# A change to a kernel

A Trainium2 kernel in raw Bass. Each change is traced through the code before it is run; then its result is given, and at the end why.

## The inputs

From the reference program:

~~~python
D_MODEL = 1024
BATCH = 1
SEQ = 256
DEPTH = 2
GRID_W = 64
N_BRANCH = 4
BRANCH_W = 256
HEAD_DIM = 64
ATT_HEADS = 4
ATT_KV_HEADS = 2
ATT_BLOCK = 128
ROPE_THETA = 10000.0
QK_EPS = 1e-6
RW_HEADS = 4
RW_DECAY_LORA = 64
RW_A_LORA = 64
RW_G_LORA = 128
RW_GN_EPS = 64e-5
RW_SIZES = (BRANCH_W, BRANCH_W, BRANCH_W, RW_DECAY_LORA, RW_DECAY_LORA, RW_A_LORA, RW_G_LORA)
RW_COLS = sum(RW_SIZES)
S5_GROUP = 16
S5_GROUPS = BRANCH_W // S5_GROUP
S5_STATE = 64
ML_HEADS = 4
ML_CHUNK = 64
ML_CONV_W = 5
IN_SIZES = (ATT_HEADS * HEAD_DIM, ATT_KV_HEADS * HEAD_DIM, ATT_KV_HEADS * HEAD_DIM, RW_COLS, BRANCH_W,
            2 * BRANCH_W, BRANCH_W, 2 * ML_HEADS, 2 * ML_HEADS, BRANCH_W)
IN_COLS = sum(IN_SIZES)
D_FF = 2816
N_EXPERTS = 8
TOP_K = 2
D_FF_EXPERT = 3584
N_DENSE = (DEPTH + 1) // 2
N_MOE = DEPTH // 2
ALPHA = (2 * DEPTH) ** 0.25
BETA = (8 * DEPTH) ** -0.25
LN_EPS = 1e-5
kernel_name = 'hybrid_gated_parallel_encoder'
~~~

## The kernel

This version passes the check below. Parts that the changes do not touch are left out, as marked.

~~~python
from contextlib import ExitStack
import numpy as np
import concourse.bass as bass
from concourse import mybir
from concourse.alu_op_type import AluOpType as ALU
F32 = mybir.dt.float32
I32 = mybir.dt.int32
U32 = mybir.dt.uint32
ACT = mybir.ActivationFunctionType
AX = mybir.AxisListType.X
P = 128
T = 256
TT = T // P
D = 1024
KT = D // P
DEPTH = 2
W = 256
NBR = 4
HD = 64
# ... lines 20 to 22 left out
NE = 8
DFE = 3584
S5T = 8
ALPHA = (2 * DEPTH) ** 0.25
CAP = 96
RING = 4
EX_RING = 7
# ... lines 30 to 38 left out
EX_STEPS = DFE // P
STRIP = 64
# ... lines 41 to 43 left out
PV = {}
# ... lines 45 to 49 left out
PM = {}
# ... lines 51 to 54 left out
CO = {}
# ... lines 56 to 59 left out
NCO = sum(n for _, n in CO.values())
def constants():
    c = np.zeros((P, NCO), np.float32)
    def put(name, a):
        at, n = CO[name]
# ... lines 65 to 112 left out
def encoder(nc, A):
    with ExitStack() as ctx:
        def sb(name, shape, dt=F32):
            return ctx.enter_context(nc.sbuf_tensor(name, shape, dt))
        def sem(name):
            return ctx.enter_context(nc.semaphore(name))
        banks = [ctx.enter_context(nc.psum_tensor(f"bank{i}", [P, 512], F32)) for i in range(8)]
        RB = 6
        ring = sb("ring", [P, RING, UNIT])
        x_tok = sb("x_tok", [P, TT, D])
        xT = sb("xT", [P, KT, T])
        brT = sb("brT", [P, NBR, 2, T])
        cst = sb("cst", [P, NCO])
# ... lines 126 to 131 left out
        ln_cols = sb("ln_cols", [P, 2 * DEPTH, 2, KT])
        gate_more = sb("gate_more", [P, 2 * 512])
        n_pass = sb("n_pass", [P, 1], I32)
        ro_idx = sb("ro_idx", [P, TT, 8], U32)
        ARENA = 19328
        arena = sb("arena", [P, ARENA])
        def area(at, *shape):
            n = int(np.prod(shape))
            assert at + n <= ARENA, (at, shape)
            v = arena[:, at:at + n]
            if len(shape) == 1:
                return v
            names = "abcde"[:len(shape)]
            return v.rearrange(f"p ({' '.join(names)}) -> p {' '.join(names)}", **dict(zip(names, shape)))
        def C(name, k=0, n=None):
            at, m = CO[name]
            return cst[:, at + k:at + (m if n is None else k + n)]
        def V(name, k=0, n=1):
            at, _ = PV[name]
            return pv[:, at + k:at + k + n]
        def M(name, k=0, n=None):
            at, m = PM[name]
            return pm[:, at + k:at + (m if n is None else k + n)]
        ident = C("ident")
        EPS6, EPSG, EPSL, HALFPI = (C("eps", k, 1) for k in range(4))
        S = {n: sem(n) for n in (
            "bank_filled", "act_freed", "dve_freed", "act_step", "dve_step", "pool_step", "x_loaded", "ident_loaded", "cst_loaded", "par_loaded", "par2_loaded",
            "lnp_loaded", "ln_cols_loaded", "xT_ready", "xT_ready_dve", "p_ready", "pads_zeroed", "unit_used", "stored",
            "at_qg", "at_sq", "at_rs", "at_qr", "at_v", "at_max", "at_exp", "at_p", "at_pT", "at_done",
            "rw_params", "rw_scaled", "rw_shift", "rw_th", "rw_tg", "rw_sg", "rw_ta", "rw_tw", "rw_gate", "rw_kk",
            "rw_sq", "rw_ss", "rw_bonus", "rw_V", "rw_cum", "rw_exp", "rw_feat", "rw_tok", "rw_M", "rw_CT", "rw_P",
            "rw_X", "rw_XT", "rw_Z", "rw_U", "rw_Y", "rw_S", "rw_yc", "rw_ysq", "rw_rs", "rw_done",
            "s5_par", "s5_mag", "s5_c", "s5_bu", "s5_fr", "s5_cos", "s5_sin", "s5_prod", "s5_prod2", "s5_z", "s5_read", "s5_poly", "s5_th", "s5_g",
            "s5_glu", "s5_done",
            "ml_conv", "ml_tanh", "ml_qk", "ml_f", "ml_ln", "ml_rows", "ml_col", "ml_v", "ml_S", "ml_D", "ml_E",
            "ml_W", "ml_em", "ml_h", "ml_done", "ml_o",
# ... lines 168 to 174 stand in the diff
        def inc(ins, name):
            issued[name] = issued.get(name, 0) + 1
            return ins.then_inc(S[name], 1)
        def stepper(eng, own):
            def step(ins, name=None, hold=True):
                name = name or own
# ... lines 181 to 188 left out
        def add_unit(key, src, shape):
# ... lines 190 to 192 left out
            dst = slot(u)[:, 0:n].rearrange(f"p ({' '.join(names)}) -> p {' '.join(names)}",
                                            **dict(zip(names, shape)))
            units[key] = u
            stream.append((key, src, dst))
        first_ff = {}
        for L in range(DEPTH):
            for k, (j, n) in enumerate(IN_UNITS):
                add_unit(("in", L, k), A["w_in"][L, j:j + n].rearrange("n p c -> p n c"), (n, D))
            for br, k in MERGE_UNITS:
                if k < 4:
                    add_unit(("gate", L, br, k),
                             A["w_gate"][L, 8 * br + 2 * k:8 * br + 2 * k + 2].rearrange("n p c -> p n c"), (2, D))
                else:
                    add_unit(("branch", L, br), A["w_branch"][L, br], (2, D))
            for k in range(4):
                add_unit(("out", L, k), A["w_out"][L, k], (2, D))
# ... lines 209 to 220 left out
        used_before = {}
        block = ctx.enter_context(nc.Block())
        at_qg, at_sq, at_rs = area(0, 3, T), area(768, 3, T), area(1536, 3, T)
        at_t, at_qr = area(2304, 3, T), area(3072, 3, T)
        at_v = area(3840, TT, P)
        at_p, at_pT = area(4096, 4, TT, T), area(6144, 4, TT, T)
# ... lines 227 to 255 left out
        ml_vt = area(6400, TT, 4, HD + 1)
        ml_S = area(7000, 2, 2, T)
        ml_E, ml_D, ml_W = area(8024, 2, 2, T), area(9048, 2, 2, T), area(10072, 2, 2, T)
        ml_h, ml_so, ml_dn = area(11096, TT, W), area(11608, 2, T), area(12120, 8)
        mg_t = area(18816, 512)
        merged = x_tok.rearrange("p a d -> p (a d)").rearrange("p (k t) -> p k t", k=KT)
# ... lines 262 to 264 left out
            if br % 2:
                return gate_old[:, k, :]
            if k < 2:
                return gate_more[:, k * 512:(k + 1) * 512]
            return gate_old[:, k + 2, :] if br else gate_rw[:, k - 2, :]
        extra = [area(UNIT * k, UNIT) for k in range(EX_RING - RING)]
# ... lines 271 to 281 stand in the diff
            return C("resid", P * doubled, P)
        XT_READY = ("xT_ready", "xT_ready_dve")
        def wait_xT(eng, call, g):
            eng.wait_ge(S[XT_READY[g % 2]], 2 * call + g // 2 + 1)
        FILL_GATES = {1: (1, 2), 3: (1, 3)}
# ... lines 287 to 293 stand in the diff
                ex_slot.append(extra[m])
                ex_loaded.append((extra_loaded[m], 0))
            else:
                u = first_ff[1] + m - len(extra)
                ex_slot.append(slot(u))
                ex_loaded.append((slot_loaded[u % RING], slot_uses(u) - 1))
        @block.tensor
        def _(pe):
            def open_bank(name, release):
# ... lines 303 to 308 left out
                return banks[n % RB]
# ... lines 310 to 314 left out
            def transposed_x(call, ready):
                b = []
                for tt in range(TT):
                    ready(tt)
                    for g in range(4):
                        if tt == 0:
                            b.append(open_bank(("xT", call, g), XT_READY[g % 2]))
                        for k in range(2):
                            last = nc.tensor.transpose(b[g][:, k * T + tt * P:k * T + (tt + 1) * P],
                                                       x_tok[:, tt, (2 * g + k) * P:(2 * g + k + 1) * P], ident)
                        if tt == TT - 1:
                            fill(last)
            def residual(bank, tt, hf, doubled):
                for q in range(4):
                    last = mm(bank[:, q * P:(q + 1) * P], xT[:, 4 * hf + q, tt * P:(tt + 1) * P], resid(doubled),
                              start=(q == 0), stop=False, skip_group_check=True)
                return last
            def project(L):
                j = 0
                for k, (j0, n) in enumerate(IN_UNITS):
                    w = unit_wait(pe, ("in", L, k))
                    for i in range(n):
                        if j % 2 == 0:
                            b = open_bank(("in", L, j // 2), "p_ready")
                        for kt in range(KT):
                            if j == 0 and kt % 2 == 0:
                                wait_xT(pe, 2 * L, kt // 2)
                            last = mm(b[:, (j % 2) * T:(j % 2 + 1) * T], w[:, i, kt * P:(kt + 1) * P], xT[:, kt, :],
                                      start=(kt == 0), stop=(kt == KT - 1))
# ... lines 344 to 533 left out
            def s5(L):
# ... lines 535 to 544 left out
                for d in range(2):
                    for half in range(2):
# ... lines 547 to 553 left out
                        for k in range(4):
                            for i in range(4):
                                col = (0, 1, 2, 2)[k]
                                last = mm(banks[6 + half][32 * i:32 * i + 32, 0:T],
                                          s5_cc[:, col, (d * S5T + half * 4 + i) * 32:(d * S5T + half * 4 + i + 1) * 32],
                                          s5_pr[k][:, i, :], start=(d == 0 and k == 0), stop=(d == 1 and k == 3),
                                          skip_group_check=True)
# ... lines 561 to 645 left out
            def out_projection(L):
# ... lines 647 to 650 left out
                for u in range(4):
                    w = unit_wait(pe, ("out", L, u))
                    for c in range(2):
                        kt = 2 * u + c
                        for k in range(4):
                            last = mm(b[k][:, :], merged[:, kt, (k // 2) * P:(k // 2 + 1) * P],
                                      w[:, c, (k % 2) * 512:(k % 2 + 1) * 512], start=False, stop=(kt == KT - 1),
                                      skip_group_check=True)
# ... lines 659 to 666 left out
            def h_products(w, bank, call=None):
                for g in range(2):
                    for kt in range(KT):
                        if call is not None and g == 0 and kt % 2 == 0:
                            wait_xT(pe, call, kt // 2)
                        last = mm(bank[:, g * T:(g + 1) * T], w[:, (g * KT + kt) * P:(g * KT + kt + 1) * P],
                                  xT[:, kt, :], start=(kt == 0), stop=(kt == KT - 1))
                last.then_inc(S["h_filled"], 1)
            def dense():
# ... lines 676 to 679 left out
                used_before["dense"] = issued["unit_used"]
                def hidden(s, i, first=True):
                    pe.wait_ge(slot_loaded[i], 16 * (u0 // RING + 1) + (s - i) * 4)
                    if not first:
                        pe.wait_ge(S["h_ready"], s - 1)
                    h_products(ring[:, i, :], banks[i % 2], None if i or not first else 1)
                def down(s, i, last_step=False):
                    pe.wait_ge(S["h_ready"], s + 1)
                    for k in range(4):
                        last = mm(banks[2 + k][:, :], ff_h[:, i, (k // 2) * P:(k // 2 + 1) * P],
                                  ring[:, i, 2 * D + (k % 2) * 512:2 * D + (k % 2 + 1) * 512],
                                  start=False, stop=last_step, skip_group_check=True)
                    last.then_inc(S["unit_used"], 1)
                hidden(0, 0)
                hidden(1, 1)
                for k in range(4):
                    residual(banks[2 + k], k // 2, k % 2, False)
                down(0, 0)
                with pe.Fori(0, FF_STEPS - 2, 4) as s:
                    for i in range(4):
                        hidden(s + i + 2, (i + 2) % 4, first=False)
                        down(s + i + 1, (i + 1) % 4)
                down(FF_STEPS - 1, (FF_STEPS - 1) % 4, True)
                issued["unit_used"] += FF_STEPS
            def router():
                b = open_bank(("route",), "ro_logits")
                for kt in range(KT):
                    if kt % 2 == 0:
                        wait_xT(pe, 3, kt // 2)
                    last = mm(b[0:NE, 0:T], M("router", kt * NE, NE), xT[:, kt, :], start=(kt == 0), stop=(kt == KT - 1))
# ... lines 710 to 712 left out
                for tt in range(TT):
                    last = nc.tensor.transpose(b[:, tt * NE:(tt + 1) * NE], logitsT[0:NE, tt * P:(tt + 1) * P],
                                               ident[0:NE, 0:NE])
                fill(last)
                pe.wait_ge(S["ro_done"], 1)
                b = open_bank(("rank",), "dve_freed")
                mm(b[:, 0:NE], C("before"), ro[:, 0, 0:NE], start=True, stop=True)
                mm(b[:, NE:2 * NE], C("ones"), ro[:, 0, 0:NE], start=True, stop=False)
                mm(b[:, NE:2 * NE], C("before"), ro[:, 0, NE:2 * NE], start=False, stop=True)
                mm(b[:, 2 * NE:3 * NE], C("ones"), ro[:, 0, 0:NE], start=True, stop=False)
                fill(mm(b[:, 2 * NE:3 * NE], C("ones"), ro[:, 0, NE:2 * NE], start=False, stop=True))
# ... lines 724 to 791 stand in the diff
                    for kt in range(KT):
                        for c in range(0, P, STRIP):
                            at = (g * KT + kt) * P + c
                            last = mm(bank[c:c + STRIP, g * CAP:(g + 1) * CAP], w[:, at:at + STRIP], rhs[:, kt, :],
                                      start=(kt == 0), stop=(kt == KT - 1), skip_group_check=True)
                last.then_inc(S["h_filled"], 1)
            pe.wait_ge(S["ident_loaded"], 16)
            transposed_x(0, lambda tt: pe.wait_ge(S["x_loaded"], 32))
            for L in range(DEPTH):
# ... lines 801 to 814 left out
                else:
                    router()
                    experts()
        def bank_of(eng, key):
            n = job_at[key]
            eng.wait_ge(S["bank_filled"], n + 1)
            return banks[n % RB]
        def two(b):
            return b[:, :].rearrange("p (a b) -> p a b", a=2)
        def flat(a):
            return a.rearrange("p a b -> p (a b)")
        @block.scalar
        def _(act):
            step = stepper(act, "act_step")
            f = nc.scalar.activation
            def read_xT(call):
                for g in (0, 2):
                    b = bank_of(act, ("xT", call, g))
                    if call == 0:
                        ins = nc.scalar.copy(xT[:, 2 * g:2 * g + 2, :], two(b))
                    else:
                        for k in range(2):
                            kt = 2 * g + k
                            ins = f(xT[:, kt, :], two(b)[:, k, :], ACT.Identity, scale=ln_cols[:, call - 1, 0, kt:kt + 1],
                                    bias=ln_cols[:, call - 1, 1, kt:kt + 1])
# ... lines 840 to 858 left out
            def attention(L):
# ... lines 860 to 869 left out
                for n in range(4):
                    b = bank_of(act, ("score", L, n))
                    act.wait_ge(S["at_max"], 4 * L + n + 1)
                    for tt in range(TT):
                        ins = f(at_p[:, n, tt, :], two(b)[:, tt, :], ACT.Exp, bias=small[:, 4 * n + tt:4 * n + tt + 1],
                                scale=HD ** -0.5, accum_out=small[:, 4 * n + 2 + tt:4 * n + 3 + tt])
# ... lines 876 to 963 left out
            def s5(L):
                act.wait_ge(S["rw_done"], L + 1)
                for i in range(S5T):
                    b = bank_of(act, ("bu", L, i))
                    step(nc.scalar.copy(s5_bu[:, i, :, :], two(b)), "s5_bu", hold=False)
                for n in range(4):
# ... lines 970 to 974 left out
                    step(f(flat(s5_cos), flat(s5_rn), ACT.Sin, scale=-6.2831850, bias=HALFPI), "s5_cos", hold=False)
                    step(f(flat(s5_sin), flat(s5_fr), ACT.Sin, scale=6.2831850), "s5_sin")
# ... lines 977 to 979 left out
                step(f(flat(s5_g), flat(s5_g), ACT.Tanh, scale=0.7978845608028654), "s5_th")
# ... lines 981 to 983 left out
                for k in range(2):
                    ins = f(s5_u[:, k, :], two(b)[:, k, :], ACT.Tanh, scale=0.25, bias=small[:, 56 + k:57 + k])
                step(ins, "s5_glu")
            def mlstm(L):
                step(f(ml_so, proj[:, MO0:MO0 + 2, 2:2 + T], ACT.Tanh, scale=0.5), "ml_o")
                b = bank_of(act, ("mlv", L))
                for tt in range(TT):
                    ins = nc.scalar.copy(ml_vt[:, tt, :, 0:HD],
                                         b[:, tt * W:(tt + 1) * W].rearrange("p (h c) -> p h c", h=4))
                step(ins, "ml_v", hold=False)
                for h in range(4):
# ... lines 995 to 999 left out
                    step(f(ml_S[:, h % 2, :, :], two(b), ACT.Copy, scale=1.0 / 32), "ml_S", hold=False)
# ... lines 1001 to 1003 left out
            def norm(k, scale):
                act.wait_ge(S["ln_sum"], TT * (k + 1))
                step(f(ln_rstd, ln_mv[:, :, 1], ACT.Ln, scale=scale * scale, bias=EPSL))
                step(f(ln_rstd, ln_rstd, ACT.Exp, scale=-0.5, bias=C("eps", 5 if scale == 0.5 else 6, 1)), "ln_rs")
            def gate_hidden(s, i, n, bank, first=False, before=0):
                act.wait_ge(S["h_filled"], before + (s + 1))
                if not first:
                    act.wait_ge(S["h_ready"], before + (s - 1))
                f(ff_sl[:, i % 2, 0:n], bank[:, 0:n], ACT.Silu).then_inc(S["h_silu"], 1)
            def dense():
                for s in range(2):
                    gate_hidden(s, s, T, banks[s], first=True)
                with act.Fori(2, FF_STEPS, 2) as s:
# ... lines 1017 to 1023 stand in the diff
                with act.Fori(0, passes) as ps:
# ... lines 1025 to 1034 stand in the diff
            act.dma_start(pm[:, :], A["pm"][0]).then_inc(S["par_loaded"], 16)
            read_xT(0)
            for L in range(DEPTH):
                act.wait_ge(S[("par_loaded", "par2_loaded")[L]], 32)
                project(L)
                if L == 0:
                    act.wait_ge(S["cst_loaded"], 16)
# ... lines 1042 to 1047 left out
                norm(2 * L, 0.5)
                read_xT(2 * L + 1)
                if L == 0:
                    dense()
                    norm(1, 1.0)
                    read_xT(2)
                else:
                    act.wait_ge(S["ro_diff"], 1)
                    step(f(ro[:, 4, 0:2], ro[:, 4, 0:2], ACT.Exp), "ro_exp")
                    experts()
                    norm(3, 1.0)
        @block.vector
        def _(dve):
            step = stepper(dve, "dve_step")
            tt_, ts, stt, cp = (nc.vector.tensor_tensor, nc.vector.tensor_scalar, nc.vector.scalar_tensor_tensor,
                                nc.vector.tensor_copy)
            DIR2 = lambda a: a.rearrange("p (d q) t -> p d q t", d=2)
            def attention(L):
# ... lines 1066 to 1069 left out
                for n, (a, m) in enumerate(((0, 2), (2, 1))):
                    b = bank_of(dve, ("rot", L, n))
                    step(tt_(at_t[:, a:a + m, :], b[:, 0:m * T].rearrange("p (a b) -> p a b", a=m),
                             bc(C("sin"), 1, m), ALU.mult), "dve_freed")
                step(tt_(at_qr, at_qg, bc(C("cos"), 1, 3), ALU.mult))
# ... lines 1075 to 1100 left out
            def beside(L, lev):
                q, r = lambda k: s5_q[:, k, :], [x[0:8, :] for x in ml_row]
                taps = ((0, 1), (2, 3, 4), (), (), (), ())[lev]
                for k in taps:
                    for j in range(4):
                        src = proj[:, MQ0 + j, k:k + T]
# ... lines 1107 to 1150 left out
                if lev == 4:
# ... lines 1152 to 1177 left out
                    for k in range(4):
                        d = k % 2
                        dst = ml_col[:, :, 8 * (k // 2) + 2 * d:8 * (k // 2) + 2 * d + 2].rearrange("p h t -> p t h")
                        ins = cp(dst, b[:, k * 16:(k + 1) * 16].rearrange("p (t r) -> p t r", t=2)[:, :, 4 * d:4 * d + 4])
                    step(ins, "ml_col")
            def rwkv(L):
# ... lines 1184 to 1252 left out
                for lev in range(6):
                    for d in range(2):
                        dst = rw_CT[:, 8 * d:8 * d + 8, :]
                        src = rw_MM[:, 2 * d:2 * d + 2, :, 0, :].rearrange("p q c t -> p (q c) t")
# ... lines 1257 to 1273 left out
                for s in range(NCH):
# ... lines 1275 to 1284 left out
                    for d in range(2):
                        y = rw_Y[:, :, ch[d] * CH:(ch[d] + 1) * CH]
                        src = b[:, d * P:(d + 1) * P].rearrange("p (q t) -> p q t", q=2)
# ... lines 1288 to 1404 left out
            def read_xT(call):
                for g in (1, 3):
# ... lines 1407 to 1409 left out
                    else:
                        for k in range(2):
                            kt = 2 * g + k
# ... lines 1413 to 1415 left out
            def products(L, br, quarters):
                for k in quarters:
                    b = bank_of(dve, ("br", L, br, k))
                    dve.wait_ge(S["mg_gate"], 16 * L + 4 * br + k + 1)
                    dst = flat(merged[:, 2 * k:2 * k + 2, :])
# ... lines 1421 to 1423 left out
            def norm(k, sums, scale, name=None):
                for tt in range(TT):
                    for hf in range(2):
                        step(nc.vector.bn_stats(ln_bs[:, tt, hf, :], sums(tt, hf)), hold=hf == 1)
                    step(nc.vector.bn_aggr(ln_mv[:, tt, :], flat(ln_bs[:, tt, :, :])), "ln_sum")
                dve.wait_ge(S["ln_rs"], k + 1)
                for tt in range(TT):
                    for hf in range(2):
                        step(ts(x_tok[:, tt, hf * 512:(hf + 1) * 512], sums(tt, hf), ln_mv[:, tt, 0:1],
                                ln_rstd[:, tt:tt + 1], ALU.subtract, ALU.mult), name, hold=False)
                if k == 3:
                    dve.wait_ge(S["lnp_loaded"], 16)
                    dve.wait_ge(S["dve_step"], issued["dve_step"])
                    for tt in range(TT):
                        for hf in range(2):
                            o = slice(hf * 512, (hf + 1) * 512)
                            step(tt_(x_tok[:, tt, o], x_tok[:, tt, o], ln_gb[:, 0, o], ALU.mult))
                            step(tt_(x_tok[:, tt, o], x_tok[:, tt, o], ln_gb[:, 1, o], ALU.add), "ln_done",
                                 hold=False)
            def gate_hidden(s, i, n, bank, before=None):
                dve.wait_ge(S["h_silu"], s + 1)
                if before is not None:
                    dve.wait_ge(S["unit_used"], s - 3 + before)
                tt_(ff_h[:, i, 0:n], ff_sl[:, i % 2, 0:n], bank[:, n:2 * n], ALU.mult).then_inc(S["h_ready"], 1)
            def dense():
                for s in range(4):
                    gate_hidden(s, s, T, banks[s % 2])
                with dve.Fori(4, 4 * (FF_STEPS // 4), 4) as s:
                    for i in range(4):
                        gate_hidden(s + i, i, T, banks[i % 2], used_before["dense"])
                for s in range(4 * (FF_STEPS // 4), FF_STEPS):
                    gate_hidden(s, s % 4, T, banks[s % 2], used_before["dense"])
            def router():
                b = bank_of(dve, ("route",))
                R = lambda k: ro[:, k, :]
                w2_ = lambda a: a.rearrange("p (t e) -> p t e", t=2)
                step(cp(logitsT[0:NE, :], b[0:NE, 0:T]), "ro_logits", hold=False)
                b = bank_of(dve, ("logits",))
                step(cp(R(1), b[:, 0:16]), "dve_freed")
                for tt in range(TT):
# ... lines 1464 to 1466 left out
                step(cp(R(3), ro_idx[:, :, :].rearrange("p a b -> p (a b)")))
# ... lines 1468 to 1473 left out
                e8 = bc(C("e8"), 1, 2)
                step(tt_(w2_(R(6)), e8, bc(ix[:, :, 0], 2, NE), ALU.is_equal))
                step(tt_(w2_(R(7)), e8, bc(ix[:, :, 1], 2, NE), ALU.is_equal))
                step(tt_(w2_(R(8)), w2_(R(6)), bc(R(5)[:, 0:2], 2, NE), ALU.mult))
                step(tt_(w2_(R(9)), w2_(R(7)), bc(R(5)[:, 2:4], 2, NE), ALU.mult))
                step(tt_(R(8), R(8), R(9), ALU.add))
                step(tt_(R(0), R(6), R(7), ALU.add), "ro_done")
                b = bank_of(dve, ("rank",))
                step(cp(R(10), b[:, 0:16]))
                step(nc.vector.tensor_reduce(R(11)[:, 0:1], b[:, 16:24], AX, ALU.max), "dve_freed")
                step(ts(R(11)[:, 1:2], R(11)[:, 0:1], float(CAP), 1.0, ALU.is_gt, ALU.add))
                step(ts(R(11)[:, 2:3], R(11)[:, 0:1], float(2 * CAP), None, ALU.is_gt))
                step(tt_(R(11)[:, 1:2], R(11)[:, 1:2], R(11)[:, 2:3], ALU.add))
                step(cp(n_pass[:, :], R(11)[:, 1:2]), "passes_ready", hold=False)
                for dst, src in ((rank9, R(10)), (choice9, R(0)), (weight9, R(8))):
                    cp(dst[:, :, 0:NE], w2_(src))
                    ins = cp(dst[:, :, NE:NE + 1], w2_(src)[:, :, 0:1])
                step(ins)
                step(ts(rank9[:, :, NE:NE + 1], rank9[:, :, NE:NE + 1], float(CAP), None, ALU.subtract))
            def experts():
# ... lines 1494 to 1535 stand in the diff
                    dve.wait_ge(S["cst_loaded"], 16)
                dve.wait_ge(S[("par_loaded", "par2_loaded")[L]], 32)
                params(L)
                attention(L)
                rwkv(L)
                s5(L)
                mlstm(L)
                products(L, 3, range(4))
                norm(2 * L, lambda tt, hf: bank_of(dve, ("out", L, 2 * tt + hf))[:, :], 0.5, "ln_z")
                if L == 0:
                    dve.wait_ge(S["ln_cols_loaded"], 16)
                read_xT(2 * L + 1)
                if L == 0:
                    dense()
                    dve.wait_ge(S["unit_used"], used_before["dense"] + FF_STEPS)
                    norm(1, lambda tt, hf: banks[2 + 2 * tt + hf][:, :], 1.0, "ln_z2")
                    read_xT(2)
                else:
# ... lines 1554 to 1560 stand in the diff
                _, src, dst = stream[u]
                if u >= RING:
                    name, value = unit_end[u - RING]
                    sp.wait_ge(S[name], value)
                sp.dma_start(dst, src).then_inc(slot_loaded[u % RING], 16)
            for tt in range(TT):
                sp.dma_start(x_tok[:, tt, :], A["x"][tt * P:(tt + 1) * P, :]).then_inc(S["x_loaded"], 16)
            u0, u1 = first_ff[0], first_ff[0] + FF_STEPS
            for s in range(FF_STEPS):
                unit_end[u0 + s] = ("unit_used", used_before["dense"] + s + 1)
# ... lines 1571 to 1573 left out
            with sp.Fori(0, FF_STEPS // 4 - 1) as q:
                for i in range(4):
                    sp.wait_ge(S["unit_used"], used_before["dense"] + 4 * q + i + 1)
# ... lines 1577 to 1581 left out
            for s in range(EX_RING):
# ... lines 1583 to 1585 left out
                sp.dma_start(ex_slot[s], A["moe"][0, s]).then_inc(ex_loaded[s][0], 16)
            def expert_unit(steps, s, src):
                sp.wait_ge(S["unit_used"], steps + (used_before["experts"] + s - EX_RING + 1))
                sp.dma_start(ex_slot[s % EX_RING], src).then_inc(ex_loaded[s % EX_RING][0], 16)
            def one_pass(ps):
                for e in range(NE):
                    steps = (ps * NE + e) * EX_STEPS
                    for s in range(EX_RING, EX_STEPS + (EX_RING if e < NE - 1 else 0)):
                        expert_unit(steps, s, A["moe"][e + s // EX_STEPS, s % EX_STEPS])
            one_pass(0)
            sp.wait_ge(S["passes_ready"], 1)
            passes = sp.value_load(n_pass[0:1, 0:1], min_val=1, max_val=3)
            with sp.If(passes > 1):
                with sp.Fori(1, passes) as ps:
                    for s in range(EX_RING):
                        expert_unit(ps * (NE * EX_STEPS), s, A["moe"][0, s])
                    one_pass(ps)
            for n in range(2 * TT):
                tt, o = n // 2, slice((n % 2) * 512, (n % 2 + 1) * 512)
                sp.wait_ge(S["ln_done"], n + 1)
                sp.dma_start(A["out"][tt * P:(tt + 1) * P, o], x_tok[:, tt, o]).then_inc(S["stored"], 16)
            sp.wait_ge(S["stored"], 16 * 2 * TT)
        @block.gpsimd
        def _(pool):
            nc.gpsimd.memset(proj[:, :, 0:2], 0.0)
            nc.gpsimd.memset(proj[:, :, 2 + T:PITCH], 0.0).then_inc(S["pads_zeroed"], 1)
            pool.dma_start(ln_cols[:, :, :, :], A["ln_cols"]).then_inc(S["ln_cols_loaded"], 16)
# ... lines 1613 to 1660 left out
def tables(a):
    f = np.float32
    cols = in_columns()
    flat = cols.reshape(-1)
# ... lines 1665 to 1757 left out
~~~

## The check

Each version is built for the chip and then run in the instruction-level simulator with its race detector on. The run must end, and the outputs must be finite and agree with the reference within bounds. A version can fail by a data race, a semaphore race, a deadlock, NaN or inf, wrong values, a read of memory that it has not written, or a refusal by the build. The simulator fills memory that was never written with NaN and refuses most reads of bytes that still belong to an earlier tile.

## Change 1, to the kernel above

~~~diff
--- before.py
+++ after.py
@@ -168,7 +168,10 @@
             "mg_gate", "mg_sum", "mg_done", "ln_sum", "ln_rs", "ln_z", "ln_z2", "ln_done", "h_filled", "h_silu",
             "h_ready", "y_lo", "y_hi",
             "ro_logits", "ro_done", "ro_diff", "ro_exp", "sel_ready", "xg_filled", "xg_ready", "sc_filled",
-            "wT_ready", "passes_ready", "rank_moved")}
+            "wT_ready", "passes_ready", "rank_moved",
+            "ys_ready", "yT_turned", "ys_lo", "ys_hi",
+            "z_filled", "z_init", "z_added", "selw_turned", "y_turned", "y_part", "xs_staged", "yT_staged", "xg_gathered",
+            "xg_moved", "part_filled")}
         slot_loaded = [sem(f"slot{i}_loaded") for i in range(RING)]
         extra_loaded = [sem(f"extra{i}_loaded") for i in range(EX_RING - RING)]
         issued = {}
@@ -271,11 +274,14 @@
         ln_gb = area(9216, 2, D)
         ln_bs, ln_mv, ln_rstd = area(11264, TT, 2, 6), area(11288, TT, 2), area(11292, TT)
         ff_sl, ff_h = area(11300, 2, T), area(11812, 4, T)
-        xg = area(12836, 2, KT, CAP)
-        ys = area(14372, D)
+        xg, xg_next = area(12836, KT, CAP), area(13604, KT, CAP)
+        ys_part, x_cols, y_cols = area(14372, 2 * P), area(14628, TT, 2 * P), area(15140, 2, CAP)
+        ys = area(12836, D)
         sel, selw, selwT = area(15396, TT, CAP), area(15588, TT, CAP), area(15780, T)
         ro = area(16036, 40, 16)
         logitsT = area(16800, T)
+        yT = area(17100, 2, KT, CAP)
+        z_sum = xT.rearrange("p k t -> p (k t)").rearrange("p (a d) -> p a d", a=TT)
         nine = [area(16676 + 20 * k, TT, NE + 2) for k in range(3)]
         rank9, choice9, weight9 = (a[:, :, 0:NE + 1] for a in nine)
         def resid(doubled):
@@ -287,7 +293,10 @@
         ROWS_LEVEL = 3
         S5_GATES = [[(2, 0), (2, 1)], [(2, 2), (2, 3)], [(3, 0)], [(3, 1)], [(3, 2)]]
         BRANCH_DONE = [("at_done", 4), ("rw_done", 1), ("s5_done", 1), ("ml_done", 1)]
-        SEL_T_STEP, SEL_STEP, GATHER_STEPS = 3, 6, range(12, 12 + KT)
+        FINAL_BANK = (4, 5, 7, 3)
+        BLOCKS = EX_STEPS // EX_RING
+        HIDDEN_BANK, HIDDEN_LAST = (0, 1, 0, 1, 0, 1, 4), (3, 3, 2, 2, 2, 2, 7)
+        ACTIVE_H = ff_h.rearrange("p a b -> p (a b)")[:, 0:EX_RING * CAP].rearrange("p (a b) -> p a b", a=EX_RING)
         ex_slot, ex_loaded = [], []
         for m in range(EX_RING):
             if m < len(extra):
@@ -724,68 +733,98 @@
             def experts():
                 all_banks_free()
                 for k in range(4):
-                    residual(banks[4 + k], k // 2, k % 2, False)
+                    residual(banks[4 + k], k // 2, k % 2, False).then_inc(S["z_filled"], 1)
                 h0 = FF_STEPS
                 used_before["experts"] = issued["unit_used"]
                 pe.wait_ge(S["sel_ready"], 1)
                 for g in range(2):
                     for k in range(4):
-                        last = gather(banks[g], k * CAP, 4 * g + k)
+                        kt = 4 * g + k
+                        last = gather(banks[g], k * CAP, lambda tt, c: x_tok[:, tt, kt * P + c:kt * P + c + STRIP])
                     last.then_inc(S["xg_filled"], 1)
                 pe.wait_ge(S["passes_ready"], 1)
                 passes = pe.value_load(n_pass[0:1, 0:1], min_val=1, max_val=3)
-                def scatter(stop):
-                    for k in range(4):
-                        last = mm(banks[4 + k][:, :], selwT[0:CAP, (k // 2) * P:(k // 2 + 1) * P],
-                                  ys[0:CAP, (k % 2) * 512:(k % 2 + 1) * 512], start=False, stop=stop,
-                                  skip_group_check=True)
+                pe.wait_ge(S["z_init"], 4)
+                def turn_y(bank, at, src, dts):
+                    for n, dt in enumerate(dts):
+                        last = nc.tensor.transpose(bank[0:CAP, at + n * P:at + (n + 1) * P], src[:, dt, :], ident)
                     return last
-                def expert(it, par):
-                    steps = pe.snap(it * EX_STEPS)
-                    loads = pe.snap(it * (16 * EX_STEPS // EX_RING))
+                def block(it, at):
+                    loads = pe.snap(at * 16)
+                    steps = pe.snap(at * EX_RING)
                     def hidden(s):
-                        sem_, before = ex_loaded[s % EX_RING]
-                        pe.wait_ge(sem_, loads + 16 * (before + s // EX_RING + 1))
-                        pe.wait_ge(S["h_ready"], steps + (h0 + s - 1))
-                        if s == SEL_T_STEP:
-                            for tt in range(TT):
-                                nc.tensor.transpose(banks[s % 2][0:CAP, 2 * CAP + tt * P:2 * CAP + (tt + 1) * P],
-                                                    selw[:, tt, :], ident)
-                        if s in GATHER_STEPS:
-                            pe.wait_ge(S["sel_ready"], it + 2)
-                            gather(banks[s % 2], 2 * CAP, s - GATHER_STEPS[0])
-                        strips(ex_slot[s % EX_RING], xg[:, par, :, :], banks[s % 2])
+                        sem_, before = ex_loaded[s]
+                        pe.wait_ge(sem_, loads + 16 * (before + 1))
+                        pe.wait_ge(S["h_ready"], steps + (h0 + s - HIDDEN_LAST[s] + 1))
+                        strips(ex_slot[s], xg, banks[HIDDEN_BANK[s]])
                     def down(s):
                         pe.wait_ge(S["h_ready"], steps + (h0 + s + 1))
-                        for hf in range(2):
+                        for dt in range(KT):
                             for c in range(0, P, STRIP):
-                                last = mm(banks[2 + hf][c:c + STRIP, :], ff_h[:, s % 4, c:c + STRIP],
-                                          ex_slot[s % EX_RING][:, 2 * D + hf * 512:2 * D + (hf + 1) * 512],
-                                          start=(s == 0), stop=(s == EX_STEPS - 1), skip_group_check=True)
+                                o = 2 * D + dt * P + c
+                                last = mm(banks[2 + dt // 4][c:c + STRIP, dt % 4 * CAP:(dt % 4 + 1) * CAP],
+                                          ex_slot[s][:, o:o + STRIP], ACTIVE_H[:, s, :],
+                                          start=(s == 0 and dt % 4 == 0), stop=(s == EX_RING - 1),
+                                          skip_group_check=True)
                         last.then_inc(S["unit_used"], 1)
-                    pe.wait_ge(S["xg_ready"], KT * it + KT)
+                    pe.wait_ge(S["xg_moved"], it + 1)
                     hidden(0)
                     hidden(1)
-                    pe.wait_ge(S["y_lo"], it + 1)
-                    pe.wait_ge(S["y_hi"], it + 1)
+                    pe.wait_ge(S["y_part"], at + 1)
+                    down(0)
+                    hidden(2)
+                    pe.wait_ge(S["yT_staged"], at + 1)
+                    turn_y(banks[6], 2 * P, y_cols, range(2)).then_inc(S["y_turned"], 1)
+                    down(1)
+                    for s in range(2, EX_RING - 1):
+                        hidden(s + 1)
+                        down(s)
+                    pe.wait_ge(S["sel_ready"], it + 2)
+                    pe.wait_ge(S["xs_staged"], at + 1)
+                    for i in range(2):
+                        last = gather(banks[7], i * CAP, lambda tt, c: x_cols[:, tt, i * P + c:i * P + c + STRIP])
+                    last.then_inc(S["xg_gathered"], 1)
                     pe.wait_ge(S["wT_ready"], it + 1)
-                    scatter(False)
-                    for s in range(EX_STEPS):
-                        if s and s + 1 < EX_STEPS:
-                            hidden(s + 1)
-                        down(s)
+                    pe.wait_ge(S["ys_ready"], at + 1)
+                    pe.wait_ge(S["z_added"], at + 1)
+                    for tt in range(TT):
+                        last = mm(banks[5][:, tt * 2 * P:(tt + 1) * 2 * P], selwT[0:CAP, tt * P:(tt + 1) * P],
+                                  ys_part[0:CAP, :], start=True, stop=True)
+                    last.then_inc(S["part_filled"], 1)
+                    down(EX_RING - 1)
+                def turn_selw(n):
+                    pe.wait_ge(S["sel_ready"], n)
+                    for tt in range(TT):
+                        last = nc.tensor.transpose(banks[6][0:CAP, tt * P:(tt + 1) * P], selw[:, tt, :], ident)
+                    last.then_inc(S["selw_turned"], 1)
                 with pe.Fori(0, passes) as ps:
-                    for e in range(NE):
-                        expert(pe.snap(ps * NE + e), e % 2)
-                pe.wait_ge(S["y_lo"], passes * NE + 1)
-                pe.wait_ge(S["y_hi"], passes * NE + 1)
+                    with pe.Fori(0, NE) as e:
+                        it = pe.snap(ps * NE + e)
+                        turn_selw(it + 1)
+                        with pe.Fori(0, BLOCKS) as b:
+                            block(it, pe.snap(it * BLOCKS + b))
+                turn_selw(passes * NE + 1)
+                pe.wait_ge(S["z_added"], passes * (NE * BLOCKS) + 1)
+                total = lambda k: mm(banks[FINAL_BANK[k]][:, :], ident, z_sum[:, k // 2, (k % 2) * 512:(k % 2 + 1) * 512],
+                                     start=True, stop=False, skip_group_check=True)
+                for k in range(3):
+                    total(k)
+                pe.wait_ge(S["y_part"], passes * (NE * BLOCKS) + 1)
+                turn_y(banks[0], 0, yT[:, 1, :, :], range(0, 4)).then_inc(S["yT_turned"], 1)
+                turn_y(banks[1], 0, yT[:, 1, :, :], range(4, 8)).then_inc(S["yT_turned"], 1)
+                total(3)
                 pe.wait_ge(S["wT_ready"], passes * NE + 1)
-                scatter(True).then_inc(S["sc_filled"], 1)
-            def gather(bank, at, kt):
+                for hf in range(2):
+                    pe.wait_ge(S[("ys_lo", "ys_hi")[hf]], 1)
+                    for tt in range(TT):
+                        last = mm(banks[FINAL_BANK[2 * tt + hf]][:, :], selwT[0:CAP, tt * P:(tt + 1) * P],
+                                  ys[0:CAP, hf * 512:(hf + 1) * 512], start=False, stop=True, skip_group_check=True)
+                last.then_inc(S["sc_filled"], 1)
+            def gather(bank, at, cols):
                 for tt in range(TT):
                     for c in range(0, P, STRIP):
-                        last = mm(bank[c:c + STRIP, at:at + CAP], x_tok[:, tt, kt * P + c:kt * P + c + STRIP],
-                                  sel[:, tt, :], start=(tt == 0), stop=(tt == 1), skip_group_check=True)
+                        last = mm(bank[c:c + STRIP, at:at + CAP], cols(tt, c), sel[:, tt, :], start=(tt == 0),
+                                  stop=(tt == 1), skip_group_check=True)
                 return last
             def strips(w, rhs, bank):
                 for g in range(2):
@@ -1017,7 +1056,10 @@
                     for i in range(2):
                         gate_hidden(s + i, i, T, banks[i])
             def experts():
-                f(ys[0:CAP, 0:512], cst[0:CAP, 0:512], ACT.Copy, scale=0.0).then_inc(S["y_lo"], 1)
+                act.wait_ge(S["z_filled"], 4)
+                for k in range(4):
+                    nc.scalar.copy(z_sum[:, k // 2, (k % 2) * 512:(k % 2 + 1) * 512], banks[4 + k][:, :])\
+                        .then_inc(S["z_init"], 1)
                 act.wait_ge(S["passes_ready"], 1)
                 passes = act.value_load(n_pass[0:1, 0:1], min_val=1, max_val=3)
                 h0 = FF_STEPS
@@ -1025,10 +1067,22 @@
                     for e in range(NE):
                         it = act.snap(ps * NE + e)
                         steps = act.snap(it * EX_STEPS)
+                        at = act.snap(it * BLOCKS)
                         for s in range(EX_STEPS):
-                            gate_hidden(h0 + s, s, CAP, banks[s % 2], before=steps)
-                        act.wait_ge(S["unit_used"], steps + (used_before["experts"] + EX_STEPS))
-                        nc.scalar.copy(ys[0:CAP, 0:512], banks[2][0:CAP, :]).then_inc(S["y_lo"], 1)
+                            b = s // EX_RING
+                            if s % EX_RING == 0:
+                                if b or e:
+                                    act.wait_ge(S["xg_gathered"], at + b)
+                                    act.wait_ge(S["y_turned"], at + b)
+                                nc.scalar.copy(x_cols, x_tok[:, :, 2 * P * b:2 * P * (b + 1)])\
+                                    .then_inc(S["xs_staged"], 1)
+                                if b == 0:
+                                    act.wait_ge(S["y_part"], at + 1)
+                                nc.scalar.copy(y_cols, yT[:, 1 - e % 2, 2 * b:2 * b + 2, :])\
+                                    .then_inc(S["yT_staged"], 1)
+                            gate_hidden(h0 + s, s, CAP, banks[HIDDEN_BANK[s % EX_RING]], before=steps)
+                act.wait_ge(S["yT_turned"], 1)
+                nc.scalar.copy(ys[0:CAP, 0:512], banks[0][0:CAP, :]).then_inc(S["ys_lo"], 1)
             act.dma_start(cst[:, 0:P], A["cst"][:, 0:P]).then_inc(S["ident_loaded"], 16)
             act.dma_start(pv[:, :], A["pv"][0]).then_inc(S["par_loaded"], 16)
             act.dma_start(cst[:, P:NCO], A["cst"][:, P:NCO]).then_inc(S["cst_loaded"], 16)
@@ -1494,42 +1548,78 @@
                 h0 = FF_STEPS
                 def choose(e):
                     for tt in range(TT):
-                        rank, choice, weight = (a[:, tt, e:e + 1] for a in nine)
-                        ts(sel[:, tt, :], C("cap"), rank, choice, ALU.is_equal, ALU.mult)
-                        ins = ts(selw[:, tt, :], C("cap"), rank, weight, ALU.is_equal, ALU.mult)
+                        if e < NE + 1:
+                            ts(sel[:, tt, :], C("cap"), rank9[:, tt, e:e + 1], choice9[:, tt, e:e + 1], ALU.is_equal,
+                               ALU.mult)
+                        if e:
+                            ins = ts(selw[:, tt, :], C("cap"), rank9[:, tt, e - 1:e], weight9[:, tt, e - 1:e],
+                                     ALU.is_equal, ALU.mult)
+                        else:
+                            ins = nc.vector.memset(selw[:, tt, :], 0.0)
                     ins.then_inc(S["sel_ready"], 1)
-                def gathered(par, kt, src):
-                    ts(xg[:, par, kt, :], src, ln_cols[:, 2, 0, kt:kt + 1], ln_cols[:, 2, 1, kt:kt + 1], ALU.mult,
-                       ALU.add).then_inc(S["xg_ready"], 1)
+                def normed(dst, kt, src):
+                    return ts(dst[:, kt, :], src, ln_cols[:, 2, 0, kt:kt + 1], ln_cols[:, 2, 1, kt:kt + 1], ALU.mult,
+                              ALU.add)
                 def expert(it, e):
                     steps = dve.snap(it * EX_STEPS)
+                    at = dve.snap(it * BLOCKS)
+                    y = yT[:, e % 2, :, :]
                     for s in range(EX_STEPS):
-                        bank = banks[s % 2]
+                        b, i = s // EX_RING, s % EX_RING
+                        bank = banks[HIDDEN_BANK[i]]
                         dve.wait_ge(S["h_silu"], steps + (h0 + s + 1))
-                        if s == SEL_T_STEP:
-                            cp(selwT[0:CAP, :], bank[0:CAP, 2 * CAP:2 * CAP + T]).then_inc(S["wT_ready"], 1)
-                        if s == SEL_STEP:
+                        if s == 1:
+                            dve.wait_ge(S["selw_turned"], it + 1)
+                            cp(selwT[0:CAP, :], banks[6][0:CAP, 0:T]).then_inc(S["wT_ready"], 1)
+                        if s == 2:
                             choose(e + 1)
-                        if s in GATHER_STEPS:
-                            gathered(1 - e % 2, s - GATHER_STEPS[0], bank[:, 2 * CAP:3 * CAP])
-                        dve.wait_ge(S["unit_used"], steps + (used_before["experts"] + s - 3))
-                        tt_(ff_h[:, s % 4, 0:CAP], ff_sl[:, s % 2, 0:CAP], bank[:, CAP:2 * CAP], ALU.mult)\
+                        if i == 3:
+                            dve.wait_ge(S["y_turned"], at + b + 1)
+                            cp(ys_part[0:CAP, :], banks[6][0:CAP, 2 * P:4 * P]).then_inc(S["ys_ready"], 1)
+                        dve.wait_ge(S["unit_used"], steps + (used_before["experts"] + s - EX_RING + 1))
+                        tt_(ACTIVE_H[:, i, :], ff_sl[:, s % 2, 0:CAP], bank[:, CAP:2 * CAP], ALU.mult)\
                             .then_inc(S["h_ready"], 1)
-                    dve.wait_ge(S["unit_used"], steps + (used_before["experts"] + EX_STEPS))
-                    cp(ys[0:CAP, 512:D], banks[3][0:CAP, :]).then_inc(S["y_hi"], 1)
+                        if i < EX_RING - 1:
+                            continue
+                        dve.wait_ge(S["xg_gathered"], at + b + 1)
+                        for k in range(2):
+                            normed(xg_next, 2 * b + k, banks[7][:, k * CAP:(k + 1) * CAP]).then_inc(S["xg_ready"], 1)
+                        if b == BLOCKS - 1:
+                            dve.wait_ge(S["xg_ready"], KT * it + 2 * KT)
+                            cp(flat(xg), flat(xg_next)).then_inc(S["xg_moved"], 1)
+                        dve.wait_ge(S["part_filled"], at + b + 1)
+                        dve.wait_ge(S["z_added"], at + b + 1)
+                        z = z_sum[:, :, 2 * P * b:2 * P * (b + 1)]
+                        tt_(z, banks[5][:, :].rearrange("p (a d) -> p a d", a=TT), z, ALU.add).then_inc(S["z_added"], 1)
+                        dve.wait_ge(S["unit_used"], steps + (used_before["experts"] + s + 1))
+                        if b:
+                            dve.wait_ge(S["y_part"], at + b + 1)
+                        for hf in range(2):
+                            src, dst = banks[2 + hf][:, 0:4 * CAP], flat(y[:, 4 * hf:4 * hf + 4, :])
+                            ins = tt_(dst, src, dst, ALU.add) if b else cp(dst, src)
+                        ins.then_inc(S["y_part"], 1)
                 choose(0)
-                nc.vector.memset(ys[0:CAP, 512:D], 0.0).then_inc(S["y_hi"], 1)
-                nc.vector.memset(selwT[0:CAP, :], 0.0).then_inc(S["wT_ready"], 1)
+                dve.wait_ge(S["sel_ready"], 1)
+                nc.vector.memset(flat(yT[:, 1, :, :]), 0.0).then_inc(S["y_part"], 1)
                 for g in range(2):
                     dve.wait_ge(S["xg_filled"], g + 1)
                     for k in range(4):
-                        gathered(0, 4 * g + k, banks[g][:, k * CAP:(k + 1) * CAP])
+                        ins = normed(xg, 4 * g + k, banks[g][:, k * CAP:(k + 1) * CAP])
+                        ins.then_inc(S["xg_ready"], 1)
+                dve.wait_ge(S["xg_ready"], KT)
+                dve.wait_ge(S["z_init"], 4)
+                nc.vector.memset(ro[:, 39, 0:1], 0.0).then_inc(S["xg_moved"], 1)
+                nc.vector.memset(ro[:, 38, 0:1], 0.0).then_inc(S["z_added"], 1)
                 passes = dve.value_load(n_pass[0:1, 0:1], min_val=1, max_val=3)
                 with dve.Fori(0, passes) as ps:
                     for e in range(NE):
                         expert(dve.snap(ps * NE + e), e)
                     ts(rank9, rank9, float(CAP), None, ALU.subtract).then_inc(S["rank_moved"], 1)
                     dve.wait_ge(S["rank_moved"], ps + 1)
+                dve.wait_ge(S["selw_turned"], passes * NE + 1)
+                cp(selwT[0:CAP, :], banks[6][0:CAP, 0:T]).then_inc(S["wT_ready"], 1)
+                dve.wait_ge(S["yT_turned"], 2)
+                cp(ys[0:CAP, 512:D], banks[1][0:CAP, :]).then_inc(S["ys_hi"], 1)
             read_xT(0)
             for L in range(DEPTH):
                 if L == 0:
@@ -1554,7 +1644,7 @@
                     router()
                     experts()
                     dve.wait_ge(S["sc_filled"], 1)
-                    norm(3, lambda tt, hf: banks[4 + 2 * tt + hf][:, :], 1.0)
+                    norm(3, lambda tt, hf: banks[FINAL_BANK[2 * tt + hf]][:, :], 1.0)
         @block.sync
         def _(sp):
             def load(u, end=None):
~~~

### Trace

1. The diff, hunk by hunk.
 - Semaphores: fifteen new names.
 - Areas: `xg` becomes one [KT, CAP] buffer. `xg_next`, `ys_part`, `x_cols`, `y_cols` and `yT` are new, `ys` moves onto `xg`, and `z_sum` is a view of `xT`.
 - Constants: `FINAL_BANK`, `BLOCKS`, `HIDDEN_BANK`, `HIDDEN_LAST`, and `ACTIVE_H` over `ff_h`.
 - PE: `experts` is split into four blocks of seven steps. Banks 0, 1 and 4 hold hidden, 2/3 down, 5 the scatter part, 6 transposes, 7 the gather.
 - ACT: copies to `z_sum`, `x_cols`, `y_cols` and half of `ys`.
 - DVE: `choose` pairs sel of e with selw of e-1; it evacuates banks 2, 3, 5, 6 and 7.
 - Final norm: reads `FINAL_BANK`.

2. Space. xg spans 12836 to 13604, xg_next to 14372, ys_part to 14628, x_cols (512) to 15140, y_cols (192) to 15332, below sel at 15396. yT spans 17100 to 18636, above logitsT's end at 17056 and inside 19328. `ACTIVE_H` needs 672 of ff_h's 1024. ys spans 12836 to 13860 and covers parts of xg and xg_next; step 10 tests that. Counted by name, semaphores come to about 131 plus the slot ones, under the 256 on the core, of which some are reserved.

3. z_sum over xT. The last readers of xT are the router and the four residuals. Each residual increments `z_filled`, and ACT waits for 4 before writing. PE waits `z_init` 4 before touching banks 4 to 7 again, and DVE waits the same before `z_added` 1. Nothing later reads xT as xT.

4. Hidden banks. Is each `HIDDEN_LAST` right? s=0 uses bank 0, last used by step 4 of the block before: distance 3. s=1 uses bank 1, last step 5: 3. s=2 to 5: 2. s=6 uses bank 4: 7. The wait `steps + (h0 + s - HIDDEN_LAST[s] + 1)` is the count after that step. For block 0 the waits of s=0, 1 and 6 pass at once, but `xg_moved` 1 follows DVE's reads of banks 0 and 1, and `z_init` covers bank 4. Loads: `at * 16` equals it*64 + 16b, the old formula.

5. Down products. `start=(s == 0 and dt % 4 == 0)`: both strips start at dt 0 and dt 4, which clears the bits of their quadrants over the whole bank; dt 1 to 3 then overwrite at s=0 and add afterwards. Output is [d, token] with lhsT [128, 64] and rhs [128, 96], which is legal. Before down(0) PE waits `y_part` at+1: one from the memset plus one per earlier block, so banks 2 and 3 are evacuated. DVE reads them after `unit_used` reaches s+1.

6. Select pipeline. `choose(0)` gives sel of expert 0 and a zero selw. In expert it, `turn_selw(it+1)` waits sel_ready it+1, so it turns the weights of the previous expert. DVE waits `selw_turned` at s=1 before `choose(e+1)` at s=2 overwrites selw. sel's previous gather was closed by `xg_gathered`, for expert 0 by `xg_filled`. PE's next gather waits sel_ready it+2. choose(8) takes column 8, which rank9 and choice9 have. Closed.

7. Data path per block. ACT stages x columns 256b; PE gathers two tiles into bank 7; DVE norms them to xg_next 2b and 2b+1. At b=3 `xg_ready` KT*it+2*KT is met (it=0: 16), and xg is overwritten after h_silu of step 27, so all hidden reads are done. Bank 7's earlier DVE reads precede `y_part`, which PE awaited. y_cols takes yT[1-e%2], the previous expert; yT[1] is zeroed for e=0, and yT[0] is first written whole by `cp` at b=0. Bank 5 is guarded by `z_added` at+1.

8. Does a cycle of waits exist? DVE at i=3 waits `y_turned`; PE turns after hidden(2), needing `yT_staged`, which ACT gives at the block's start. ACT at the next block needs `xg_gathered`, which PE issues before down(6); that gather needs `xs_staged` and sel_ready, both earlier. For b=0 ACT waits `y_part` at+1, given by DVE at the end of the previous expert without ACT's later work. No cycle appears.

9. Bank 6. selwT sits in columns 0 to 255 and y in 256 to 511. Is DVE's `cp(selwT[0:CAP, :], banks[6][0:CAP, 0:T])` at s=1 ordered before PE's `turn_y(banks[6], 2 * P, ...)` in block 0? PE's waits before turn_y include h_ready for step 0 and `yT_staged`; none of them follows that cp. So no semaphore orders them. The bytes are disjoint, but the Trainium skill says a bank and quadrant shared at one instant is a collision. In time, PE must run down(0), 16 matmuls, and hidden(2), 32 matmuls, after step 0's h_ready, while DVE needs only silu 1, whose input is already filled. The overlap does not occur on the ordinary schedule; it remains a weak point if the detector works by bank without time. All other reads of bank 6 are closed: `ys_ready` at+1 and `wT_ready` come before PE's next writes.

10. The end. turn_selw(8*passes+1), wT_ready 8*passes+1 and y_part 32*passes+1 all agree with the counts. Totals go to banks 4, 5 and 7 after `z_added`, which follows the last DVE reads of those; bank 3 waits for `y_part`. ys overwrites xg after `yT_turned`, which follows all hidden products and xg copies. The scatter adds with start False onto the totals, and norm reads the same `FINAL_BANK` order.

11. Second pass. `if b or e:` skips the wait at e=0, b=0. With passes=1 this is right, as nothing was staged. With passes=2, at=32, ACT would rewrite x_cols after silu 27 while PE's gather of block 31 may still read it: `y_part` is awaited only after that copy. That is a real race, but only if some expert gets more than 96 of 256 tokens. The mean is 64 (512 choices over 8). The drawn routing is not shown, though a CAP of 96 suggests one pass.

12. ACT's first read of x_tok follows `passes_ready`, which DVE gives after norm(2). `z_added` and `xg_moved` seeds write ro rows 38 and 39, inside 40 rows. Each is produced before its first wait.

13. Weighing. Two weak places remain: bank 6 without a semaphore edge, separated by PE's work, and x_cols in a second pass that probably does not run. Values, counts and space all close. The riskiest new access that does run is the bank 6 copy, held apart by `down(0)` and `hidden(2)` in time only. The forecast is a narrow pass, with a data race as the alternative.

Verdict before the run: it passes the check (chance of passing: 57 in 100).

### Result

The version failed with a data race.

~~~text
PsumBankConflict: PSUM bank conflict (core 0): PE WRITE(bank6) and the earlier DVE READ(bank6) both use PSUM bank 6, partitions 0-31, and nothing orders them: the earlier instruction is DVE instruction #949 and engine PE is only synchronized with DVE instructions through #948.
Prior Instruction I-8887 : DVE TensorCopy wait:S[selw_turned]>=R[DVE_tmp_8884] out=[dt.float32@arena_set+15780:[[19328, 96], [1, 256]]] in=[dt.float32@bank6_set:[[512, 96], [1, 256]]]  update:S[wT_ready]++1
Current Instruction I-4411 :  PE Matmult wait:S[yT_staged]>=R[PE_tmp_4354] out=[dt.float32@bank6_set+256:[[512, 96], [1, 128]]] in=[dt.float32@cst_set:[[4016, 128], [1, 128]], dt.float32@arena_set+15140:[[19328, 128], [1, 96]]] start_tensor_calc=True stop_tensor_calc=True is_transpose=True tile_size=(128, 128) tile_position=(0, 0) 
~~~

## Trying a fix

Step 9 found this: DVE #949 is the `selwT` copy, and I-4411, waiting only for `yT_staged`, is `turn_y` into bank 6. PE must await `wT_ready` before it. Step 11's `if b or e:` omits a wait likewise and is mended.

~~~diff
--- before.py
+++ after.py
@@ -775,4 +775,5 @@
                     hidden(2)
                     pe.wait_ge(S["yT_staged"], at + 1)
+                    pe.wait_ge(S["wT_ready"], it + 1)
                     turn_y(banks[6], 2 * P, y_cols, range(2)).then_inc(S["y_turned"], 1)
                     down(1)
@@ -785,5 +786,4 @@
                         last = gather(banks[7], i * CAP, lambda tt, c: x_cols[:, tt, i * P + c:i * P + c + STRIP])
                     last.then_inc(S["xg_gathered"], 1)
-                    pe.wait_ge(S["wT_ready"], it + 1)
                     pe.wait_ge(S["ys_ready"], at + 1)
                     pe.wait_ge(S["z_added"], at + 1)
@@ -1072,7 +1072,6 @@
                             b = s // EX_RING
                             if s % EX_RING == 0:
-                                if b or e:
-                                    act.wait_ge(S["xg_gathered"], at + b)
-                                    act.wait_ge(S["y_turned"], at + b)
+                                act.wait_ge(S["xg_gathered"], at + b)
+                                act.wait_ge(S["y_turned"], at + b)
                                 nc.scalar.copy(x_cols, x_tok[:, :, 2 * P * b:2 * P * (b + 1)])\
                                     .then_inc(S["xs_staged"], 1)
~~~

The copy increments `wT_ready` to it+1, so PE's write follows its read. No cycle arises: the copy needs `selw_turned` and silu 1, both fed by PE work issued earlier, and later blocks pass at once. The ACT waits ask for 0 at the very start and for 32 in a second pass, whose gather and turn precede them without ACT's later work. A further fault hidden behind the first remains possible, but the other bank and buffer handovers close. Chance of passing: 84 in 100.

The patched version passed the check.

The run confirms the order at bank 6; the patched version was not run on a chip. The patch cures that fault: PE now waits at `turn_y` until the copy has read the bank. "waiting only for `yT_staged`" is I-4411's own wait; PE had also awaited step 0's `h_ready`. "must await `wT_ready`" is too strong: `turn_y` after `down(1)` would be ordered by step 1's `h_ready`. No run tested the ACT hunk alone.

## Why change 1 failed

The columns are disjoint, but the Trainium skill's PSUM page decides the case: ordering goes by bank and quadrant, not by address. Before change 1 the copy read the step's own hidden bank and preceded that step's `h_ready`, which PE awaited before refilling that bank. On a chip only an actual overlap in time collides, with an error and wrong data; forty-eight matmuls probably separate the two, but nothing guarantees it.

The trace in hindsight. Step 9 found the exact pair and correctly said that no PE wait before `turn_y` follows the copy. It then closed the matter by time: "The overlap does not occur on the ordinary schedule". Its count of 16 plus 32 matmuls is right, but a duration is not an order. DVE's copy also depends on ACT through `h_silu`, so its start is not fixed by PE's queue. Step 13 repeated the error by ranking the place as a weak point under a pass.

Step 11's second fault, ACT rewriting `x_cols` at the start of a second pass, holds by the code. The patched version closes it by dropping `if b or e:`, so that ACT awaits `xg_gathered` and `y_turned` at every block; the first block of all asks for 0. Whether the test input takes a second pass is not shown.

To carry over. When a change lets two engines use different columns of one PSUM bank in a common quadrant, check that the later engine has awaited a semaphore raised by the earlier engine's access, by a later compute instruction of that engine, or by an engine that had awaited one of these; a trailing nop's increment and matmuls issued in between are no substitute.
